# A change to a kernel

A Trainium2 kernel in Tile. Each change is traced through the code before it is run; then its result is given, and at the end why.

## The inputs

From the reference program:

~~~python
D_MODEL = 1024
BATCH = 1
SEQ = 256
DEPTH = 2
DEC_BATCH = 8
DEC_SEQ = 4
PAST_LEN = 2048
PAGE_SIZE = 128
N_MIXERS = 2
N_GDN_LAYERS = (DEPTH + 1) // 2
N_SSM_LAYERS = DEPTH // 2
CONV_WIDTH = 4
EPS = 1e-6
GDN_QK_HEADS = 8
GDN_V_HEADS = 16
GDN_HEAD_DIM = 128
GDN_QK_DIM = GDN_QK_HEADS * GDN_HEAD_DIM
GDN_V_DIM = GDN_V_HEADS * GDN_HEAD_DIM
GDN_CONV_DIM = 2 * GDN_QK_DIM + GDN_V_DIM
GDN_PROJ = GDN_CONV_DIM + GDN_V_DIM + 2 * GDN_V_HEADS
GDN_CHUNK = 64
SSM_D_INNER = 2 * D_MODEL
SSM_HEAD_DIM = 64
SSM_HEADS = SSM_D_INNER // SSM_HEAD_DIM
SSM_GROUPS = 4
SSM_STATE = 128
SSM_CONV_DIM = SSM_D_INNER + 2 * SSM_GROUPS * SSM_STATE
SSM_PROJ = SSM_D_INNER + SSM_CONV_DIM + SSM_HEADS
SSM_CHUNK = 64
FFN_HIDDEN = ((-(-8 * D_MODEL // 3) + 255) // 256) * 256
kernel_name = "hybrid_gdn_ssd_adaln_decode_step"
~~~

The reference program's inputs, by name, type and shape:

~~~text
x_prompt: float32 [1, 256, 1024]
x_sample: float32 [8, 4, 1024]
c_prompt: float32 [1, 1024]
c_sample: float32 [8, 1024]
state_gdn: float32 [1, 8, 16, 128, 128]
state_gdn_conv: float32 [1, 8, 3, 4096]
state_ssm: float32 [1, 8, 32, 64, 128]
state_ssm_conv: float32 [1, 8, 3, 3072]
w_mod: float32 [2, 1024, 6144]
b_mod: float32 [2, 6144]
norm_mix: float32 [2, 1024]
norm_ffn: float32 [2, 1024]
norm_final: float32 [1024]
gdn_w_in: float32 [1, 1024, 6176]
gdn_conv_w: float32 [1, 4, 4096]
gdn_a_log: float32 [1, 16]
gdn_dt_bias: float32 [1, 16]
gdn_norm: float32 [1, 128]
gdn_w_out: float32 [1, 2048, 1024]
ssm_w_in: float32 [1, 1024, 5152]
ssm_conv_w: float32 [1, 4, 3072]
ssm_conv_b: float32 [1, 3072]
ssm_a_log: float32 [1, 32]
ssm_dt_bias: float32 [1, 32]
ssm_d: float32 [1, 32]
ssm_norm: float32 [1, 2048]
ssm_w_out: float32 [1, 2048, 1024]
ffn_w_gate_up: float32 [2, 1024, 5632]
ffn_w_down: float32 [2, 2816, 1024]
~~~

## The kernel

This version passes the check below. Parts that the changes do not touch are left out, as marked.

~~~python
from contextlib import ExitStack, contextmanager
import concourse.bass as bass
import concourse.tile as tile
from concourse import mybir
from concourse._compat import with_exitstack
F32 = mybir.dt.float32
F32R = mybir.dt.float32r
I32 = mybir.dt.int32
AF = mybir.ActivationFunctionType
ALU = mybir.AluOpType
ADD, SUB, MUL, MIN, MAX = ALU.add, ALU.subtract, ALU.mult, ALU.min, ALU.max
P = 128
NP_ = 256
NS = 32
NT = NP_ + NS
NB = 8
DM = 1024
KD = DM // P
# ... lines 19 to 22 left out
def tile_hybrid_step(ctx: ExitStack, tc: tile.TileContext, I, O):
    nc = tc.nc
    V, S, G, T, SY = nc.vector, nc.scalar, nc.gpsimd, nc.tensor, nc.sync
    const = ctx.enter_context(tc.tile_pool(name="const", bufs=1))
    wp = ctx.enter_context(tc.tile_pool(name="wp", bufs=1))
    psd = ctx.enter_context(tc.tile_pool(name="psd", bufs=3, space=bass.MemoryType.PSUM))
    psm = ctx.enter_context(tc.tile_pool(name="psm", bufs=2, space=bass.MemoryType.PSUM))
    half = []
    pss = ctx.enter_context(tc.tile_pool(name="pss", bufs=1, space=bass.MemoryType.PSUM))
    dram = ctx.enter_context(tc.tile_pool(name="dram", bufs=1, space=bass.MemoryType.DRAM))
    def pm(shape, name, tag="f"):
        if tag == "m" and half:
            if len(half) == 1:
                half.append(psm.tile([P, 512], F32, tag="m", name=name))
                t = half[1][:, 0:256]
            else:
                t = half.pop()[:, 256:512]
        else:
            t = psm.tile([P, 512], F32, tag=tag, name=name)
        n = 1
        for s in shape[1:]:
            n *= s
        v = t[:shape[0], :n]
        if len(shape) == 3:
            v = v.rearrange("p (a b) -> p a b", a=shape[1])
        elif len(shape) == 4:
            v = v.rearrange("p (a b c) -> p a b c", a=shape[1], b=shape[2])
        return v
    def mm(out, lhsT, rhs, start=True, stop=True):
        return T.matmul(out, lhsT=lhsT, rhs=rhs, start=start, stop=stop)
    def burst(calls):
        first = calls[0]()
        with tc.issue_after(first.ins), tc.high_priority(offset=4000):
# ... lines 56 to 59 left out
    def tt(out, a, b, op):
        V.tensor_tensor(out=out, in0=a, in1=b, op=op)
    def ts(out, a, s1, s2, o0, o1=ALU.bypass):
        V.tensor_scalar(out=out, in0=a, scalar1=s1, scalar2=s2, op0=o0, op1=o1)
    def act(out, a, f, bias=0.0, scale=1.0, accum=None):
        if accum is None:
            return S.activation(out=out, in_=a, func=f, bias=bias, scale=scale)
        else:
            return S.activation(out=out, in_=a, func=f, bias=bias, scale=scale, accum_out=accum)
    def cp(out, a):
        S.activation(out=out, in_=a, func=AF.Copy)
    ident = const.tile([P, P], F32, name="ident")
    ones = const.tile([P, P], F32, name="ones")
# ... lines 73 to 78 left out
    def sel(ap, pattern, base, cm, op=ALU.is_ge, fill=0.0):
        G.affine_select(out=ap, in_=ap, pattern=pattern, compare_op=op, fill=fill, base=base,
# ... lines 81 to 83 left out
    csT = const.tile([P, KD, 32], F32, name="csT")
    G.memset(csT, 0.0)
    G.memset(ones, 1.0)
# ... lines 87 to 105 left out
    x = const.tile([P, KD, NT], F32, name="x")
    hh = const.tile([P, KD, NT], F32R, name="hh")
    hl = const.tile([P, KD, NT], F32R, name="hl")
    vT = [const.tile([P, P], F32, name=f"vT{i}") for i in range(4)]
    bmodT = vT[0][:, 0:96].rearrange("p (l s k) -> p l s k", l=2, s=6)
    nmix = lambda l: vT[0][:, 96 + 8 * l:104 + 8 * l]
    nffn = lambda l: vT[0][:, 112 + 8 * l:120 + 8 * l]
    nfin = vT[2][:, 120:128]
    cwg = vT[1].rearrange("p (w r) -> p w r", w=4)
    cws = vT[2][:, 0:120].rearrange("p (w r) -> p w r", w=5)
    nwssm = vT[3][:, 0:16]
    nwg = vT[3][:, 16:17]
    def raw_tile(name):
# ... lines 119 to 129 stand in the diff
                burst([lambda q=q, k=k, r=r_: mm(pmod[32 * q:32 * q + 32, :], csT[:, k, :], r[:, 256 * q:256 * q + 256],
# ... lines 131 to 137 stand in the diff
        pt = pm([P, 2, P], "pt")
        for h in range(2):
            T.transpose(pt[:, h, :], mt[:, h * P:(h + 1) * P], ident)
        tt(m.rearrange("p (q h) r -> p h q r", h=2),
           pt.rearrange("p h (q r) -> p h q r", q=4)[:, :, :, 0:9],
           bmodT[:, l, s, :].rearrange("p (q h) -> p h q", h=2).unsqueeze(3).to_broadcast([P, 2, 4, 9]), ADD)
        if s in (1, 4):
            nw = nmix(l) if s == 1 else nffn(l)
            stt(m, m, 1.0, nw.unsqueeze(2).to_broadcast([P, KD, 9]), ADD, MUL)
        yield
    mod = {(l, s): const.tile([P, KD, 9], F32, name=f"modT{l}{s}") for l in range(2) for s in range(6)}
    todo = []
    def queue_mods(l, ss_):
        for s in ss_:
            todo.append(mod_steps(l, s, mod[l, s]))
    done = [0]
    def fill(n=1):
        while n > 0 and todo:
            try:
                next(todo[0])
                n -= 1
                done[0] += 1
            except StopIteration:
                todo.pop(0)
    def ensure(rounds):
        fill(8 * rounds - done[0])
    neaS = const.tile([P, 32], F32, name="neaS")
    lnw = const.tile([P, 1], F32, name="lnw")
    class Norm:
        def add(self, k):
            if k == 0:
                self.acc = wp.tile([P, NT], F32, tag="acc", name="acc", bufs=1)
                act(self.acc, x[:, k, :], AF.Square)
                return
            sq = sqt("sq")
            act(sq, x[:, k, :], AF.Square)
            if k < KD - 1:
                tt(self.acc, self.acc, sq, ADD)
# ... lines 176 to 178 left out
            self.ss = pm([P, NT], "ss", "f" if half else "m")
            mm(self.ss, ones, self.acc, stop=False)
            self.mm = mm(self.ss, ones, sq, start=False)
        def rstd(self):
            r = wp.tile([P, NT], F32, tag="rs", name="rs", bufs=1)
# ... lines 184 to 186 left out
        def apply(self, A, B, u=None, W=None, c0=0, at=()):
            r = None if u is not None else self.rstd()
            t = sqt("hs")[:, 0:256].rearrange("p (k t) -> p k t", k=KD)
            t4 = t.rearrange("p k (b t) -> p k b t", t=4)
            xs = (x if u is None else u)[:, :, NP_:NT].rearrange("p k (b t) -> p k b t", t=4)
            bc = lambda a: a[:, :, 1:9].unsqueeze(3).to_broadcast([P, KD, NB, 4])
            tt(t4, xs, bc(A), MUL)
            if u is None:
                tt(t, t, r[:, NP_:NT].unsqueeze(1).to_broadcast([P, KD, NS]), MUL)
            tt(t4, t4, bc(B), ADD)
            cp(hh[:, :, NP_:NT], t)
            tt(hl[:, :, NP_:NT], t, hh[:, :, NP_:NT].bitcast(F32), SUB)
            for k in range(KD):
                for i, a_ in enumerate(at):
                    if a_ == k:
                        load_early(W, c0, 4 * i, 4)
                if u is None:
                    v = sqt("hu")[:, 0:NP_]
                    stt(v, x[:, k, 0:NP_], A[:, k, 0:1], r[:, 0:NP_], MUL, MUL)
                    h = act(hh[:, k, 0:NP_], v, AF.Identity, bias=B[:, k, 0:1])
                    last = stt(hl[:, k, 0:NP_], v, B[:, k, 0:1], hh[:, k, 0:NP_].bitcast(F32), ADD, SUB)
                else:
                    v = u[:, k, 0:NP_]
                    ts(v, v, A[:, k, 0:1], B[:, k, 0:1], MUL, ADD)
                    cp(hh[:, k, 0:NP_], v)
                    tt(hl[:, k, 0:NP_], v, hh[:, k, 0:NP_].bitcast(F32), SUB)
            if u is None:
                self.after = [h, last]
        @contextmanager
        def behind(self):
            with tc.issue_after(self.after[0].ins), tc.issue_after(self.after[1].ins), \
                    tc.issue_after(self.mm.ins):
                yield
    def residual(k, ps, gt):
        stt(x[:, k, 0:NP_], ps[:, 0:NP_], gt[:, k, 0:1], x[:, k, 0:NP_], MUL, ADD)
        u = wp.tile([P, NS], F32, tag="ru", name="ru", bufs=2)
        tt(u.rearrange("p (b t) -> p b t", t=4), ps[:, NP_:NT].rearrange("p (b t) -> p b t", t=4),
           gt[:, k, 1:9].unsqueeze(2).to_broadcast([P, NB, 4]), MUL)
        tt(x[:, k, NP_:NT], x[:, k, NP_:NT], u, ADD)
    def chunk_load(W, c0, k0, nk, off=100):
        r = raw_tile("rw")
        n = nk * 256
        SY.dma_start(r[:, :n].rearrange("p (k c) -> p k c", c=256),
                     W[k0 * P:(k0 + nk) * P, c0:c0 + 256].rearrange("(k p) c -> p k c", p=P))
        wh = wp.tile([P, 1024], F32R, tag="wh", name="wh", bufs=4)
        wl = wp.tile([P, 1024], F32R, tag="wl", name="wl", bufs=2)
        with tc.high_priority(offset=off):
            cp(wh[:, :n], r[:, :n])
            tt(wl[:, :n], r[:, :n], wh[:, :n].bitcast(F32), SUB)
        return wh, wl
    early = {}
    def load_early(W, c0, k0, nk):
        early[c0, k0] = chunk_load(W, c0, k0, nk, 0)
    def dense_chunk(ps, W, c0, k0, nk, kr, xh, xl):
        wh, wl = early.pop((c0, k0), None) or chunk_load(W, c0, k0, nk)
        for m in range(2):
            for k in range(nk):
                o = k * 256 + m * P
                kk = k0 + k
# ... lines 246 to 249 left out
    def dense_g(ps, W, c0, nK, xh, xl):
        ps.extend(psd.tile([P, NT], F32, tag="d", name="pd") for _ in range(2))
        for k0 in range(0, nK, 4):
            yield from dense_chunk(ps, W, c0, k0, min(4, nK - k0), (0, nK), xh, xl)
# ... lines 254 to 274 left out
    def mix(a, na, b, nb):
        j = 0
        for i in range(na):
            next(a, None)
            yield
            while (j + 1) * na <= (i + 1) * nb:
                next(b, None)
                j += 1
                yield
        yield from a
        yield from b
    def take(g, n):
        for _ in range(n):
            next(g, None)
            yield
    def mods(n):
        for _ in range(n):
            fill(1)
# ... lines 293 to 296 left out
    def plan(text, kinds):
        gens, n = [], 0
        for w in text.split():
            make, steps = kinds[w[0]]
            gens.append(make(int(w[1:])))
            n += steps or int(w[1:])
        return chain_gens(*gens), n
    def load32(W, c0):
        r = raw_tile("rw32")
        rv = r[:, :KD * 32].rearrange("p (k c) -> p k c", c=32)
        SY.dma_start(rv, W[:, c0:c0 + 32].rearrange("(k p) c -> p k c", p=P))
        wh = wp.tile([P, 1024], F32R, tag="wh", name="wh32", bufs=4)
        wl = wp.tile([P, 1024], F32R, tag="wl", name="wl32", bufs=2)
        G.memset(wh.bitcast(F32), 0.0)
        G.memset(wl.bitcast(F32), 0.0)
        whv = wh.rearrange("p (k c) -> p k c", c=P)
        wlv = wl.rearrange("p (k c) -> p k c", c=P)
        cp(whv[:, :, 0:32], rv)
        tt(wlv[:, :, 0:32], rv, whv[:, :, 0:32].bitcast(F32), SUB)
        return whv, wlv
    def dense32(W, c0, xh, xl):
        ps = psd.tile([P, NT], F32, tag="d", name="pd")
        whv, wlv = early.pop((c0, 32), None) or load32(W, c0)
        for k in range(KD):
            mm(ps, whv[:, k, :], xh[:, k, :], start=(k == 0), stop=False)
            mm(ps, wlv[:, k, :], xh[:, k, :], start=False, stop=False)
            mm(ps, whv[:, k, :], xl[:, k, :], start=False, stop=(k == KD - 1))
# ... lines 324 to 329 left out
    def newton_rsqrt(sp, out, a, n, nm):
        y = sp.tile([P, n], F32, tag=nm + "y", name="ny")
        u = sp.tile([P, n], F32, tag=nm + "u", name="nu")
        ts(y.bitcast(I32), a.bitcast(I32), -0.5, 1597463007.0, MUL, ADD)
# ... lines 334 to 394 left out
            o = sp.tile([P, 4, 32], F32, tag="cvo", name="cvo", bufs=2)
# ... lines 396 to 440 left out
    bteA = const.tile([P, 4], F32, name="bteA")
    elS = const.tile([P, 4, 4, NB], F32, name="elS")
    kqs = const.tile([P, 2, 2, 4, NS], F32, name="kqs")
    epA = const.tile([P, 2, 2, P], F32, name="epA")
# ... lines 445 to 463 left out
    def gdn(gt1, nrm):
        W = I["gdn_w_in"][0]
        gst = ExitStack()
        half.append(0)
        gp = gst.enter_context(tc.tile_pool(name="gp", bufs=1))
        sp = gst.enter_context(tc.tile_pool(name="gsp", bufs=2))
# ... lines 470 to 580 left out
        def z_pair(j):
            r, q = j // 4, j % 4
            ps = []
            yield from dense_g(ps, W, 4096 + j * 256, KD, hh, hl)
            zs = sp.tile([P, 2, 256], F32, tag="zs", name="zs", bufs=4)
            for e in range(2):
                gate(ps[e], zs[:, e, :], zsm[:, r, e, q, :])
            zss[j] = zs
            yield
# ... lines 590 to 603 left out
        def v_pair(j):
# ... lines 605 to 608 left out
            for e in range(2):
                vf.append(sp.tile([P, 256], F32, tag="kf", name="vf"))
# ... lines 611 to 638 left out
        with tc.tile_pool(name="gp1", bufs=1) as p1:
# ... lines 640 to 655 left out
            def k_pair(p_):
# ... lines 657 to 659 left out
                for m in range(2):
                    j = 2 * p_ + m
                    kf.append(sp.tile([P, 256], F32, tag="kf", name="kf"))
# ... lines 663 to 752 left out
        def pre(j):
# ... lines 754 to 760 left out
            for c in range(2):
                for e in range(2):
                    ts(PP[:, c, e, :], PP[:, c, e, :], nb[:, c, 2 * j + e:2 * j + e + 1], 0.0, ADD, MIN)
            act(PP, PP, AF.Exp)
            pres[j] = (PP, U, Kd)
            for c in range(2):
# ... lines 767 to 772 left out
                gx = lambda x: GM[:, x:x + 1, :].to_broadcast([P, 2, P])
# ... lines 774 to 788 left out
                for o in (32, 64, 96):
# ... lines 790 to 793 left out
                    tt(U[:, c, :, o:], yd[:, c, :, o:], p[:, :, o:], SUB)
                    v = U[:, c]
                yield
        def scan(j):
            vt, zs = vts.pop(j), zss.pop(j)
            PP, U, Kd = pres.pop(j)
# ... lines 800 to 803 left out
            for c in range(2):
# ... lines 805 to 835 left out
                for e in range(2):
                    act(junk, o[:, c, e, :], AF.Square, accum=oss[:, c, e:e + 1])
# ... lines 838 to 840 left out
            rsel = lambda a: a[:, j:16:8].unsqueeze(2).to_broadcast([P, 2, 2])
            tt(oss, oss, rsel(rq2), MUL)
            f4 = lambda a: a.rearrange("p a b -> p (a b)")
            ts(f4(oss), f4(oss), 1.0 / P, EPS, MUL, ADD)
            newton_rsqrt(p2, f4(rr), f4(oss), 4, "n4")
            tt(rr, rr, rsel(rq), MUL)
            for c in range(2):
                for e in range(2):
                    ts(o[:, c, e, :], o[:, c, e, :], rr[:, c, e:e + 1], None, MUL)
# ... lines 850 to 861 left out
            tt(ol[:, :, 0:NP_], zs, oh[:, :, 0:NP_].bitcast(F32), SUB)
            ogt[j] = (oh, ol)
            yield
        def sample(r):
# ... lines 866 to 872 left out
            gx = lambda x: GM[:, x:x + 1, :].to_broadcast([P, 2, P])
# ... lines 874 to 903 left out
            tt(epA[:, r], t2, p, SUB)
            po = apply_n([cb[:, e, :] for e in range(2)], epA[:, r])
# ... lines 906 to 908 left out
            for e in range(2):
                act(junk, qo[:, e, :], AF.Square, accum=oss[:, e:e + 1])
            ts(oss, oss, rq2[:, 16 + r:17 + r], 1.0 / P, MUL, MUL)
            ts(oss, oss, EPS, None, ADD)
            rr = p2.tile([P, 2], F32, tag="srr", name="srr")
            newton_rsqrt(p2, rr, oss, 2, "n2")
            ts(rr, rr, rq[:, 16 + r:17 + r], None, MUL)
            pO = pm([P, 2, P], "spO")
            for e in range(2):
                ts(qo[:, e, :], qo[:, e, :], rr[:, e:e + 1], None, MUL)
# ... lines 919 to 923 left out
        def sample_out(r, qs):
            for q in qs:
                oh, ol = ogt[4 * r + q]
                og = zsm[:, r, :, q, :]
                cp(oh[:, :, NP_:NT], og)
                tt(ol[:, :, NP_:NT], og, oh[:, :, NP_:NT].bitcast(F32), SUB)
# ... lines 930 to 937 left out
        proj = out_proj(I["gdn_w_out"][0], ((0, 8), (8, 16)), 16, OV(0), OV(1), gt1, nrm)
        run = lambda g: [None for _ in g]
        run(pre(0))
        fk = dict(v=(v_pair, 7), z=(z_pair, 5), m=(mods, 0), s=(sample, 9), p=(lambda n: take(proj, n), 0),
                  o=(lambda n: sample_out(n // 100, range(n // 10 % 10, n % 10)), 1))
        for j, (line, more) in enumerate((
                ("v2 m4 v3", 3),
                ("v4 m1 m3 z4", 6),
                ("m4 s0 v5", -2),
                ("m2 z5 v6", -1),
                ("v7 z6 m1 o004", 1),
                ("z7 p4 m1 s1", 0),
                ("m4 p5", 3),
                ("p1 o102 m3 p6 m1 o123", -1))):
            fl, n = plan(line, fk)
            weave((scan(j), 14), (pre(j + 1) if j < 7 else None, 13), (fl, n + more))
        cv.flush()
        run(sample_out(1, range(3, 4)))
        ensure(3)
# ... lines 957 to 962 stand in the diff
        ah = fp.tile([P, KF, NT], F32R, name="ah")
        al = fp.tile([P, KF, NT], F32R, name="al")
        W, WD = I["ffn_w_gate_up"][l], I["ffn_w_down"][l]
        def main():
            for p_ in range(KF // 2):
                pg, pu, gs = [], [], []
                yield from dense_g(pg, W, p_ * 256, KD, hh, hl)
                for m in range(2):
                    t = fp.tile([P, NT], F32, tag="gs", name="gs", bufs=4)
                    act(t, pg[m], AF.Silu)
                    gs.append(t)
                yield from dense_g(pu, W, FFN + p_ * 256, KD, hh, hl)
                for m in range(2):
                    k = 2 * p_ + m
                    t = gs[m]
                    tt(t, t, pu[m], MUL)
                    cp(ah[:, k, :], t)
                    tt(al[:, k, :], t, ah[:, k, :].bitcast(F32), SUB)
            yield from out_proj(WD, ((0, KF),), KF, ah, al, gt2, nrm)
        work = late(fst)
        with prev.behind():
            next(work)
# ... lines 985 to 990 stand in the diff
    def pattern(lp, src, outs, coefs, n, nm, vw=None):
        t = late_tile(lp, nm)
        h_ = t[:, 0:n]
        cp(h_, src)
        vw = vw or (lambda a: a)
        for i, (o, (c_, m_)) in enumerate(zip(outs, coefs)):
# ... lines 997 to 1004 stand in the diff
            sel(selB[:, q, :].rearrange("p (b s t) -> p b s t", s=4, t=4), [[-4, NB], [0, 4], [-1, 4]], -32 * q, 1,
                ALU.not_equal, 1.0)
        kB = late_tile(lp, "kB").bitcast(F32).rearrange("p (j x) -> p j x", j=8)
        for r in range(2):
            G.tensor_copy(kB[:, 4 * r:4 * r + 4, :].rearrange("p j (b s t) -> p (j b) s t", s=4, t=4),
                          kqs[:, r, 0].rearrange("p q (b t) -> p (q b) t", t=4).unsqueeze(2).to_broadcast([P, 32, 4, 4]))
        KB = [lp.tile([P, 8 * P], F32R, name=f"KB{v}") for v in range(2)]
        for h2 in range(2):
            pk = pm([P, 4, P], "lk")
            for i in range(4):
                T.transpose(pk[:, i, :], kB[:, 4 * h2 + i, :], ident)
            pattern(lp, pk.rearrange("p a b -> p (a b)"), [KB[v][:, 512 * h2:512 * h2 + 512] for v in range(2)],
                    [(cK[:, v:v + 1], mK[:, v:v + 1]) for v in range(2)], 512, "lk")
        ddA = late_tile(lp, "ddA")[:, 0:512].bitcast(F32).rearrange("p (i x) -> p i x", i=4)
        for i in range(4):
            ts(ddA[:, i, :], epA[:, i // 2, i % 2, :], bteA[:, i:i + 1], None, MUL)
        DB = lp.tile([P, 2, 4, 256], F32R, name="DB")
        for q in range(4):
            pd = pm([P, 512], "ld")
            mm(pd, selB[:, q, :], ddA.rearrange("p a b -> p (a b)"))
            pattern(lp, pd, [DB[:, :, q, :]], [(cD, pat[:, 1:2])], 512, "ld",
                    lambda a: a.rearrange("p (r y) -> p r y", r=2))
        KZ = [lp.tile([P, 8 * P], F32R, name=f"KZ{i}") for i in range(3)]
        for t in KZ:
            G.memset(t.bitcast(F32), 0.0)
        rows = lambda b: slice(32 * (b // 2), 32 * (b // 2) + 32)
        fillz = lambda b: G.tensor_copy(KZ[b % 3][rows(b)], KB[b % 2][rows(b)])
        fillz(0)
        fillz(1)
        yield
        for b in range(NB):
            if b > 0 and b + 1 < NB:
                if b >= 2:
                    G.memset(KZ[(b + 1) % 3][rows(b - 2)].bitcast(F32), 0.0)
                fillz(b + 1)
            for r in range(2):
                s0 = late_tile(lp, "s0u").bitcast(F32)
                s0v = s0.rearrange("p (h v) -> p h v", h=8)
                SY.dma_start(s0v, I["state_gdn"][0, b, 8 * r:8 * r + 8].rearrange("h k v -> k h v"))
                for q2 in range(2):
                    pu = pm([P, 4, P], "lu")
                    for i in range(2):
                        q = 2 * q2 + i
                        mm(pu[:, 2 * i:2 * i + 2, :].rearrange("p e v -> p (e v)"),
                           KZ[b % 3][:, (4 * r + q) * P:(4 * r + q + 1) * P], DB[:, r, q, :])
# ... lines 1050 to 1054 left out
    def ssm(gt1, nrm):
        W = I["ssm_w_in"][0]
        gst = ExitStack()
        gp = gst.enter_context(tc.tile_pool(name="sp0", bufs=1))
        yh = gp.tile([P, 16, NT], F32R, name="yh")
        yl = gp.tile([P, 16, NT], F32R, name="yl")
        dtb = gp.tile([P, 32], F32, name="sdtb")
        SY.dma_start(dtb, I["ssm_dt_bias"][0].partition_broadcast(P))
        Dp = gp.tile([P, 16], F32, name="Dp")
        Dr = gp.tile([P, 32], F32, name="Dr")
        SY.dma_start(Dr, I["ssm_d"][0].partition_broadcast(P))
# ... lines 1066 to 1070 left out
        zsA = kqs.rearrange("p r x q t -> p (r x) q t")
# ... lines 1072 to 1080 left out
        sp = gst.enter_context(tc.tile_pool(name="sp1", bufs=2))
# ... lines 1082 to 1084 left out
        f2 = lambda a: a.rearrange("p a b -> p (a b)")
        f3 = lambda a: a.rearrange("p a b c -> p (a b c)")
        def decays():
            pdt = dense32(W, 5120, hh, hl)
            room = [sp.tile([P, 2, 384], F32, tag="sD", name="dec", bufs=3).rearrange("p e t -> p (e t)")
                    for _ in range(2)]
# ... lines 1091 to 1093 left out
                def tile(shape, dtype=F32, tag=None, name=None):
                    i = 0 if at_[0] + shape[1] <= 768 else 1
                    o = at_[i]
                    at_[i] += shape[1]
                    return room[i][0:shape[0], o:o + shape[1]]
            dtT = Carve.tile([32, 512])
            cp(dtT[:, 0:NP_], pdt[0:32, 0:NP_])
            cp(dtT[:, 256:384].rearrange("p (q t) -> p q t", q=4),
               pdt[0:32, NP_:NT].unsqueeze(1).to_broadcast([32, 4, NS]))
            cp(dtT[:, 384:512].rearrange("p (b s t) -> p b s t", s=4, t=4),
               pdt[0:32, NP_:NT].rearrange("p (b t) -> p b t", t=4).unsqueeze(2).to_broadcast([32, NB, 4, 4]))
# ... lines 1105 to 1108 left out
            tt(dt, ptd, dtb.unsqueeze(1).to_broadcast([P, 4, 32]), ADD)
            softplus(Carve, f2(dt), 128, "ss")
            tt(la, dt, neaS.unsqueeze(1).to_broadcast([P, 4, 32]), MUL)
            for q in range(4):
                s = slice(32 * q, 32 * q + 32)
# ... lines 1114 to 1145 left out
            mm(f2(plast), lastS, f2(cum))
            tt(te, plast, cum, SUB)
            ts(c01, te[:, 0, :], -1.0, None, MUL)
# ... lines 1149 to 1153 left out
        def group_rstd(pn, n):
            u = sp.tile([P, 2], F32, tag="gru", name="gru")[:, :n]
            r = sp.tile([P, 2], F32, tag="grr", name="grr")[:, :n]
            ts(u, pn[:, 0:n], 0.25 / 512, EPS, MUL, ADD)
            newton_rsqrt(sp, r, u, n, f"gr{n}")
            d = sqt("dg")[:, 0:n * P]
            for c in range(n):
                ts(d[:, c * P:(c + 1) * P], ident, r[:, c:c + 1], None, MUL)
            mm(pn[:, 256:256 + n * P], ones, d)
            return pn[:, 256:256 + n * P]
        cv = Conv(sp, cws, I["state_ssm_conv"][0], 24, O[5][0, 0], O[9][0], True)
        def bc_pair(p_):
            ps = []
            yield from dense_g(ps, W, 4096 + p_ * 256, KD, hh, hl)
# ... lines 1168 to 1180 left out
        def x_pair(g, h2):
            if h2 == 0:
                xfs[g] = sp.tile([P, 4, NP_], F32, tag="xf", name="xf")
                xts[g] = sp.tile([P, 2, 4, P], F32, tag="xt", name="xt")
            xf, xt = xfs[g], xts[g]
            ps = []
            yield from dense_g(ps, W, 2048 + (4 * g + 2 * h2) * P, KD, hh, hl)
            for m in range(2):
                pp = 2 * h2 + m
                at = cv.block(ps[m], 4 * g + pp)
                cv.silu(at, xf[:, pp, :], xsA[:, pp, g, :])
                yield
            px = pm([P, 2, 2, P], "pxt")
            for m in range(2):
                for c in range(2):
                    T.transpose(px[:, c, m, :], xf[:, 2 * h2 + m, c * P:(c + 1) * P], ident)
            hs_ = 8 * g + 4 * h2
            for c in range(2):
                tt(xt[:, c, 2 * h2:2 * h2 + 2, :].rearrange("p k (e y) -> p (k e) y", e=2),
                   px[:, c].rearrange("p k (e y) -> p (k e) y", e=2),
                   dt[:, c, hs_:hs_ + 4].unsqueeze(2).to_broadcast([P, 4, 64]), MUL)
            yield
        def z_pair(g, h2):
            ps = []
            yield from dense_g(ps, W, (4 * g + 2 * h2) * P, KD, hh, hl)
            zf = sp.tile([P, 2, NP_], F32, tag="zf", name="zf", bufs=4)
            for m in range(2):
                gate(ps[m], zf[:, m, :], zsA[:, 2 * h2 + m, g, :])
            zfs[g, h2] = zf
            yield
        def prep(g):
            for pp in range(4):
                D = sp.tile([P, 2, 384], F32, tag="sD", name="D", bufs=3)
                h0 = 8 * g + 2 * pp
# ... lines 1215 to 1221 left out
                Ds[g, pp] = D
                yield
        def core(g, pt="m"):
            xf, xt = xfs.pop(g), xts.pop(g)
            CBm = epA.rearrange("p r e t -> p (r e) t")[:, 0:3, :]
            pcb = pm([P, 3, P], "pcb", pt)
            mm(f2(pcb[:, 0:2, :]), BC[:, g, 0:P], BC[:, 4 + g, :])
            mm(pcb[:, 2, :], BC[:, g, P:NP_], BC[:, 4 + g, P:NP_])
            yield
            tt(CBm[:, 0:3:2, :], pcb[:, 0:3:2, :], triU.unsqueeze(1).to_broadcast([P, 2, P]), MUL)
            V.tensor_copy(CBm[:, 1, :], pcb[:, 1, :])
            for pp in range(4):
                D = Ds.pop((g, pp))
                tt(D, D, f2(CBm).unsqueeze(1).to_broadcast([P, 2, 384]), MUL)
                py = pm([P, NP_], "py", pt)
                for e in range(2):
                    s = slice(64 * e, 64 * e + 64)
                    mm(py[s, :], xt[:, 0, pp, s], D[:, e, 0:256], stop=False)
                for e in range(2):
                    s = slice(64 * e, 64 * e + 64)
                    mm(py[s, P:], xt[:, 1, pp, s], D[:, e, 256:384], start=False)
                yield
                blk = 4 * g + pp
                stt(xf[:, pp, :], xf[:, pp, :], Dp[:, blk:blk + 1], py, MUL, ADD)
                tt(xf[:, pp, :], xf[:, pp, :], zfs[g, pp // 2][:, pp % 2, :], MUL)
                if pp == 0:
                    sq = sp.tile([P, NP_], F32, tag="sqa", name="sqa", bufs=1)
                    act(sq, xf[:, pp, :], AF.Square)
                else:
                    s1 = sqt("ssq")[:, 0:NP_]
                    act(s1, xf[:, pp, :], AF.Square)
                    tt(sq, sq, s1, ADD)
                yield
            pn = pm([P, 512], "spn", pt)
            for c in range(2):
                mm(pn[:, c:c + 1], sq[:, c * P:(c + 1) * P], ones[:, 0:1])
            xv = xt.rearrange("p c k (e y) -> p c (k e) y", e=2)
            for c in range(2):
                tt(xv[:, c], xv[:, c], te[:, c, 8 * g:8 * g + 8].unsqueeze(2).to_broadcast([P, 8, 64]), MUL)
            r = group_rstd(pn, 2)
            pst = pm([P, 4, P], "pst", pt)
            for pp in range(4):
                for c in range(2):
                    mm(pst[:, pp, :], xt[:, c, pp, :], Bt[:, c, g, :], start=(c == 0), stop=(c == 1))
# ... lines 1266 to 1269 left out
            for pp in range(4):
                blk = 4 * g + pp
                stt(xf[:, pp, :], xf[:, pp, :], nwssm[:, blk:blk + 1], r, MUL, MUL)
                cp(yh[:, blk, 0:NP_], xf[:, pp, :])
                tt(yl[:, blk, 0:NP_], xf[:, pp, :], yh[:, blk, 0:NP_].bitcast(F32), SUB)
                yield
        pyo = []
        def s0_products():
            kms = sp.tile([P, 1024], F32, tag="skms", name="skms", bufs=1)
            G.memset(kms, 0.0)
            masked_blocks(kms, BCs[:, 1])
            pyo.append(pss.tile([P, 512], F32, tag="s", name="pyo"))
            for b in range(NB):
                hs = []
                for h2 in range(2):
                    h0 = raw_tile("h0")
                    SY.dma_start(h0.rearrange("p (k n) -> p k n", k=8),
                                 I["state_ssm"][0, b, 16 * h2:16 * h2 + 16].rearrange("(k e) p n -> (e p) k n", e=2))
                    for gi in range(2):
                        s = slice(512 * gi, 512 * gi + 512)
# ... lines 1290 to 1293 left out
                        cp(h0[:, s], f2(pt))
                        hs.append(h0[:, s])
# ... lines 1296 to 1299 left out
        kg = lambda a: a.rearrange("p (g k) -> p k g", k=4).unsqueeze(3).to_broadcast([P, 4, 4, NS])
        scb_ = []
        def sample_decays():
            cbs = sp.tile([P, 1024], F32, tag="skms", name="scbs", bufs=1).rearrange("p (i t) -> p i t", i=8)
            scb_.append(cbs)
            SY.dma_start(cbs, cumsd[:].partition_broadcast(P))
            yield
            for i in range(8):
                ts(cbs[:, i, :], cbs[:, i, :], cumA[:, i:i + 1], 0.0, SUB, MIN)
            act(cbs, cbs, AF.Exp)
            yield
        def sample():
            cbs = scb_[0]
            pcb = pm([P, P], "apcb")
            mm(pcb, f2(BCs[:, 0]), f2(BCs[:, 1]))
# ... lines 1315 to 1319 left out
            for pp in range(4):
                T.transpose(pxa[:, pp, :], f2(xsA[:, pp]), ident)
            xtA = sp.tile([P, 512], F32, tag="hT", name="xtA")
            cp(xtA, f2(pxa))
# ... lines 1324 to 1328 left out
            yA = sp.tile([P, 512], F32, tag="hT", name="yA")
            tt(yA.rearrange("p (h y) -> p h y", h=8), pyo[0].rearrange("p (h y) -> p h y", h=8),
               ecA.unsqueeze(2).to_broadcast([P, 8, 64]), MUL)
            tt(yA, yA, py, ADD)
            pyT = pm([P, 4, P], "pyT")
            for pp in range(4):
                T.transpose(pyT[:, pp, :], yA[:, pp * P:(pp + 1) * P], ident)
            yield
            y1 = sp.tile([P, 4, 4, NS], F32, tag="so", name="y1s", bufs=1)
# ... lines 1338 to 1374 stand in the diff
                  (prep(g) if g < 4 else None, np_), (side if m else None, m + smore))
        cv.flush()
# ... lines 1377 to 1382 stand in the diff
        bB = late_tile(lp, "bB")[:, 0:512].bitcast(F32).rearrange("p (j x) -> p j x", j=4)
        G.tensor_copy(bB.rearrange("p j (b s t) -> p (j b) s t", s=4, t=4),
                      BCs[:, 0].rearrange("p q (b t) -> p (q b) t", t=4).unsqueeze(2).to_broadcast([P, 32, 4, 4]))
        pk = pm([P, 4, P], "lb")
        for i in range(4):
            T.transpose(pk[:, i, :], bB[:, i, :], ident)
        BB = lp.tile([P, 4, 2, P], F32R, name="BB")
        pattern(lp, pk.rearrange("p a b -> p (a b)"), [BB[:, :, v, :] for v in range(2)],
                [(cK[:, v:v + 1], mK[:, v:v + 1]) for v in range(2)], 512, "lb",
                lambda a: a.rearrange("p (g n) -> p g n", g=4))
        XB = lp.tile([P, 4, 512], F32R, name="XB")
        for g in range(4):
            xt_ = late_tile(lp, "xB").bitcast(F32)
# ... lines 1396 to 1403 left out
            tt(xw, px, dtwB[:, 8 * g:8 * g + 8].unsqueeze(2).to_broadcast([P, 8, 64]), MUL)
            pattern(lp, xw.rearrange("p a b -> p (a b)"), [XB[:, g, :]], [(cD, pat[:, 1:2])], 512, "lx")
        yield
        for bq in range(4):
            for h2 in range(2):
                hv, Bz = [], []
                for g in (2 * h2, 2 * h2 + 1):
                    t = lp.tile([P, 2 * P], F32R, tag="Bz", name="Bz", bufs=3)
                    act(t, BB[:, g].rearrange("p v n -> p (v n)").bitcast(F32), AF.Copy, scale=mB[:, bq:bq + 1])
                    Bz.append(t)
                for v in range(2):
                    t = late_tile(lp, "h0u").bitcast(F32).rearrange("p (k n) -> p k n", k=8)
                    SY.dma_start(t, I["state_ssm"][0, 2 * bq + v, 16 * h2:16 * h2 + 16].rearrange(
                        "(k e) p n -> (e p) k n", e=2))
                    hv.append(t)
                for k2 in range(4):
                    pu = pm([P, 2, 2, P], "lsu")
                    for i in range(2):
                        k = 2 * k2 + i
                        g, pp = 2 * h2 + k // 4, k % 4
                        mm(pu[:, i].rearrange("p v n -> p (v n)"), XB[:, g, pp * P:(pp + 1) * P], Bz[k // 4])
                    for i in range(2):
                        k = 2 * k2 + i
                        g, pp = 2 * h2 + k // 4, k % 4
                        for v in range(2):
                            o = 8 * g + 2 * bq + v
                            stt(hv[v][:, k, :], hv[v][:, k, :], elP[:, pp, o:o + 1], pu[:, i, v, :], MUL, ADD)
# ... lines 1431 to 1435 left out
    nrm = Norm()
    with tc.tile_pool(name="boot", bufs=1) as bp:
        cin = bp.tile([9, DM], F32, name="cin")
        SY.dma_start(cin[0:1], I["c_prompt"])
        SY.dma_start(cin[1:9], I["c_sample"])
        act(cin, cin, AF.Silu)
        pc = pm([P, KD, 32], "pc")
        for k in range(KD):
            T.transpose(pc[:, k, 0:9], cin[:, k * P:(k + 1) * P], ident[:9, :9])
        cp(csT[:, :, 0:9], pc[:, :, 0:9])
        fill(2)
        vr = [bp.tile([P, P], F32, name=f"vr{i}") for i in range(4)]
        rw = lambda a: a.rearrange("(r c) -> r c", c=P)
        SY.dma_start(vr[0][0:96], I["b_mod"].rearrange("l (r c) -> (l r) c", c=P))
        SY.dma_start(vr[0][96:112], I["norm_mix"].rearrange("l (r c) -> (l r) c", c=P))
        SY.dma_start(vr[0][112:128], I["norm_ffn"].rearrange("l (r c) -> (l r) c", c=P))
        for i, n in enumerate((P, P, NS)):
            t = bp.tile([P, DM], F32, name=f"xt{i}")
            src = I["x_prompt"][0, i * P:(i + 1) * P, :] if i < 2 else I["x_sample"].rearrange("b t d -> (b t) d")
# ... lines 1455 to 1460 left out
            if i < 2:
                fill(2)
# ... lines 1463 to 1465 left out
        fill(4)
        for k in range(KD):
            nrm.add(k)
        r = nrm.rstd()
        xr = bp.tile([P, KD, NT], F32, name="xr")
        for k in range(KD):
            tt(xr[:, k, :], x[:, k, :], r, MUL)
        SY.dma_start(vr[1], I["gdn_conv_w"].rearrange("o w (r c) -> (o w r) c", c=P))
        SY.dma_start(vr[2][0:96], I["ssm_conv_w"].rearrange("o w (r c) -> (o w r) c", c=P))
        SY.dma_start(vr[2][96:120], I["ssm_conv_b"].rearrange("o (r c) -> (o r) c", c=P))
        SY.dma_start(vr[2][120:128], rw(I["norm_final"]))
        SY.dma_start(vr[3][0:16], I["ssm_norm"].rearrange("o (r c) -> (o r) c", c=P))
        SY.dma_start(vr[3][16:17], I["gdn_norm"])
# ... lines 1479 to 1482 left out
        for t in (vT[1], vT[2][:, 0:120], vT[3][:, 0:17]):
            ts(t, t, 0.5, None, MUL)
        ensure(2)
        early[6144, 32] = load32(I["gdn_w_in"][0], 6144)
        nrm.apply(mod[0, 1], mod[0, 0], xr, I["gdn_w_in"][0], 1024, ())
    gt1, sh2, sc2, gt2 = [mod[0, s] for s in (2, 3, 4, 5)]
    nrm = Norm()
    gdn(gt1, nrm)
    half.clear()
    nrm.apply(sc2, sh2, None, I["ffn_w_gate_up"][0], 0, (0,))
    c2 = ctx.enter_context(tc.tile_pool(name="const2", bufs=1))
# ... lines 1494 to 1497 left out
    pat = c2.tile([P, 3], F32, name="pat")
    cK = c2.tile([P, 2], F32, name="cK")
    mK = c2.tile([P, 2], F32, name="mK")
    cD = c2.tile([P, 1], F32, name="cD")
    with tc.tile_pool(name="boot2", bufs=1) as bp:
# ... lines 1503 to 1509 left out
        V.tensor_copy(pat, pp_[:, :, 0])
        mD = pat[:, 1:2]
        ts(cD, mD, -2.0, 1.0, MUL, ADD)
        pv2 = bp.tile([P, 2], F32, name="pv2")
        ts(pv2[:, 0:1], pat[:, 2:3], -1.0, 1.0, MUL, ADD)
        V.tensor_copy(pv2[:, 1:2], pat[:, 2:3])
        cl = bp.tile([P, 1], F32, name="cl")
        ts(cl, pat[:, 0:1], -2.0, 1.0, MUL, ADD)
        ts(cK, pv2, cl, None, MUL)
        ts(mK, pv2, pat[:, 0:1], None, MUL)
    xsA = c2.tile([P, 4, 4, NS], F32, name="xsA")
    dtwB = c2.tile([P, 32], F32, name="dtwB")
    elP = c2.tile([P, 4, 32], F32, name="elP")
    BCs = c2.tile([P, 2, 4, NS], F32, name="BCs")
    mods1 = [mod[1, s] for s in range(6)]
# ... lines 1525 to 1536 stand in the diff
            self.w = fin.tile([P, DM], F32, name="nfb")
            SY.dma_start(self.w, I["norm_final"].partition_broadcast(P))
            self.y = [fin.tile([P, DM], F32, name=f"y{i}") for i in range(3)]
            self.ss = fin.tile([P, 3, 6], F32, name="fss")
            G.memset(self.ss, 1.0)
            G.memset(self.ss[:, :, 5], EPS)
        def add(self, k):
            if k % 2 == 0 and k < 6:
                return
            k0, c = (k - 1, k // 2) if k < 6 else (k, k - 3)
            w = (k + 1 - k0) * P
            for i, n in enumerate((P, P, NS)):
                p_ = pm([P, 256], "fa", "m" if i == 2 else "f")
                for m in range(k + 1 - k0):
                    T.transpose(p_[:n, m * P:(m + 1) * P], x[:, k0 + m, i * P:i * P + n], ident)
                act(sqt("fjunk")[:n, 0:w], p_[:n, 0:w], AF.Square, scale=DM ** -0.5, accum=self.ss[:n, i, c:c + 1])
                tt(self.y[i][:n, k0 * P:k0 * P + w], p_[:n, 0:w], self.w[:n, k0 * P:k0 * P + w], MUL)
        def finish(self):
# ... lines 1555 to 1557 left out
            newton_rsqrt(fin, r, a, 3, "nf")
            for i, n in enumerate((P, P, NS)):
                dst = O[0][0, i * P:(i + 1) * P, :] if i < 2 else O[1].rearrange("b t d -> (b t) d")
                for h, s in enumerate((slice(0, 512), slice(512, DM)) if i < 2 else (slice(0, DM),)):
                    y = self.y[i][:n, s]
                    if h == 1:
                        act(y, y, AF.Copy, scale=r[:n, i:i + 1])
                    else:
                        ts(y, y, r[:n, i:i + 1], None, MUL)
# ... lines 1567 to 1573 stand in the diff
        'gdn_norm', 'gdn_w_out', 'ssm_w_in', 'ssm_conv_w', 'ssm_conv_b', 'ssm_a_log', 'ssm_dt_bias', 'ssm_d',
        'ssm_norm', 'ssm_w_out', 'ffn_w_gate_up', 'ffn_w_down']
_OUTS = [(1, 256, 1024), (8, 4, 1024), (1, 1, 16, 128, 128), (1, 1, 3, 4096), (1, 1, 32, 64, 128), (1, 1, 3, 3072),
         (1, 8, 16, 128, 128), (1, 8, 3, 4096), (1, 8, 32, 64, 128), (1, 8, 3, 3072)]
def kernel(**inputs):
    import numpy as _np
    import concourse.bacc as _bacc
    import concourse.tile as _tile
    from concourse import mybir as _mybir
    from concourse.bass_utils import run_bass_kernel_spmd as _run
    nc = _bacc.Bacc("TRN2", target_bir_lowering=False, num_devices=1)
    arrays, I, O = {}, {}, []
    for name in _INS:
        a = _np.ascontiguousarray(inputs[name])
        arrays[f"in_{name}_dram"] = a
        I[name] = nc.dram_tensor(f"in_{name}_dram", a.shape, _mybir.dt.from_np(a.dtype), kind="ExternalInput").ap()
    for i, shape in enumerate(_OUTS):
        O.append(nc.dram_tensor(f"out_{i}_dram", shape, _mybir.dt.float32, kind="ExternalOutput").ap())
    with _tile.TileContext(nc) as tc:
        tile_hybrid_step(tc, I, O)
    r = _run(nc, [arrays], core_ids=[0])
    return tuple(r.results[0][f"out_{i}_dram"] for i in range(len(_OUTS)))
~~~

## The check

Each version is built for the chip and then run in the instruction-level simulator with its race detector on. The run must end, and the outputs must be finite and agree with the reference within bounds. A version can fail by a data race, a semaphore race, a deadlock, NaN or inf, wrong values, a read of memory that it has not written, or a refusal by the build. The simulator fills memory that was never written with NaN and refuses most reads of bytes that still belong to an earlier tile. Tile gives a tile its slot at its first write; tiles of one tag take their slots in the order in which the code first writes them, while other ready work may be reordered; a deadlock over slots is found when the kernel is built.

## Change 1, to the kernel above

~~~diff
--- before.py
+++ after.py
@@ -119,11 +119,12 @@
         return wp.tile([P, 1024], F32, tag="raw", name=name, bufs=6)
     def sqt(name):
         return wp.tile([P, NT], F32, tag="sq", name=name, bufs=3)
+    spare = []
     def mod_steps(l, s, m):
         pmod = pss.tile([P, 256], F32, tag="s", name=f"mod{l}{s}")
         rs_ = []
         for k in range(KD):
-            r = raw_tile(f"wm{l}{s}{k}")
+            r = spare.pop(0)() if spare else raw_tile(f"wm{l}{s}{k}")
             SY.dma_start(r, I["w_mod"][l, k * P:(k + 1) * P, s * DM:(s + 1) * DM])
             rs_.append(r)
             if k % 2:
@@ -131,7 +132,7 @@
                                                  start=(k == 1), stop=(k == KD - 2))
                        for k, r_ in ((k, rs_[1]), (k - 1, rs_[0])) for q in range(4)])
                 rs_.clear()
-            if k < KD - 1:
+            if k:
                 yield
         mt = sqt("mt")[:, 0:256]
         cp(mt, pmod)
@@ -957,6 +958,11 @@
         run(proj)
         ensure(6)
         gst.close()
+    def hold(nrm, tiles):
+        spare.extend(tiles)
+        fill(3)
+        with tc.issue_after(nrm.mm.ins):
+            fill(4)
     def ffn(l, gt2, prev, nrm, late, n_late, n_mods):
         fst = ExitStack()
         fp = fst.enter_context(tc.tile_pool(name=f"ffn{l}", bufs=1))
@@ -985,6 +991,11 @@
         fill(n_mods[0])
         n_mods[1] = n_mods[1] if l == 0 else 96 - done[0]
         weave((main(), 136), (work, n_late), (mods(n_mods[1]), n_mods[1] + n_mods[2]) if n_mods[1] > 0 else (None, 0))
+        if l == 0:
+            ensure(8)
+            early[5120, 32] = load32(I["ssm_w_in"][0], 5120)
+            load_early(I["ssm_w_in"][0], 4096, 0, 4)
+            hold(nrm, [lambda: late_tile(lps[0], "wms").bitcast(F32)] * 4)
         fst.close()
     def late_tile(lp, name):
         return lp.tile([P, 1024], F32R, tag="st", name=name, bufs=4)
@@ -997,8 +1008,10 @@
             u = (late_tile(lp, nm + "u")[:, 0:n] if i else t[:, n:2 * n]).bitcast(F32)
             act(u, src, AF.Copy, scale=m_)
             stt(o, vw(h_.bitcast(F32)), c_, vw(u), MUL, ADD)
+    lps = []
     def late_gdn(fst):
         lp = fst.enter_context(tc.tile_pool(name="lateg", bufs=1))
+        lps.append(lp)
         selB = lp.tile([P, 4, P], F32, name="selB")
         G.memset(selB, 0.0)
         for q in range(4):
@@ -1338,37 +1351,40 @@
             tt(y1, xsA, kg(Dp), MUL)
             tt(f3(y1), f3(y1), f2(pyT), ADD)
             yield
-            tt(f3(y1), f3(y1), f3(zsA), MUL)
             sq = sp.tile([P, 4, P], F32, tag="hT", name="sqs")
-            act(f2(sq), f3(y1), AF.Square)
-            pn = pm([P, 512], "apn")
-            for pp in range(4):
-                mm(pn[:, 0:1], sq[:, pp, :], ones[:, 0:1], start=(pp == 0), stop=(pp == 3))
-            yield
-            r = group_rstd(pn, 1)
-            tt(y1, y1, kg(nwssm), MUL)
+            G.memset(sq[:, :, 96:P], 0.0)
+            yv = lambda a: a[:, :, NP_:NT].rearrange("p (g k) t -> p k g t", k=4)
             y1k = y1.rearrange("p k g t -> p k (g t)")
-            tt(y1k, y1k, r.unsqueeze(1).to_broadcast([P, 4, P]), MUL)
-            yv = lambda a: a[:, :, NP_:NT].rearrange("p (g k) t -> p k g t", k=4)
-            cp(yv(yh), y1)
-            tt(yv(yl), y1, yv(yh).bitcast(F32), SUB)
-            yield
+            for g0, g1 in ((0, 3), (3, 4)):
+                gs, cs = slice(g0, g1), slice(32 * g0, 32 * g1)
+                tt(y1[:, :, gs], y1[:, :, gs], zsA[:, :, gs], MUL)
+                act(sq[:, :, cs], y1k[:, :, cs], AF.Square)
+                pn = pm([P, 512], "apn")
+                for pp in range(4):
+                    mm(pn[:, 0:1], sq[:, pp, :], ones[:, 0:1], start=(pp == 0), stop=(pp == 3))
+                yield
+                r = group_rstd(pn, 1)
+                tt(y1[:, :, gs], y1[:, :, gs], kg(nwssm)[:, :, gs], MUL)
+                tt(y1k[:, :, cs], y1k[:, :, cs], r[:, cs].unsqueeze(1).to_broadcast([P, 4, 32 * (g1 - g0)]), MUL)
+                cp(yv(yh)[:, :, gs], y1[:, :, gs])
+                tt(yv(yl)[:, :, gs], y1[:, :, gs], yv(yh)[:, :, gs].bitcast(F32), SUB)
+                yield
         s0 = s0_products()
         seq = chain_gens
-        fill(4)
+        fill(1)
         weave((decays(), 6), (seq(*[bc_pair(p_) for p_ in range(4)]), 29), (mods(4), 18))
         smp_ = sample()
         proj = out_proj(I["ssm_w_out"][0], ((0, 12), (12, 16)), 16, yh, yl, gt1, nrm)
         kinds = dict(x=(lambda n: x_pair(n // 10, n % 10), 7), z=(lambda n: z_pair(n // 10, n % 10), 5), m=(mods, 0),
                      s=(lambda n: take(s0, n), 0), D=(lambda n: sample_decays(), 2), S=(lambda n: take(smp_, n), 0),
                      p=(lambda n: take(proj, n), 0),
-                     Z=(lambda n: mix(z_pair(n // 100, n // 10 % 10), 5, take(smp_, n % 10), n % 10), 9))
+                     Z=(lambda n: mix(z_pair(n // 100, n // 10 % 10), 5, take(smp_, n % 10), n % 10), 11))
         for g, (line, more, side, smore, nc_, np_, tag) in enumerate((
                 ("z01 z00 x00 x01", 3, "m8", 8, 0, 8, "m"),
                 ("z11 x10 x11 z10", 5, "s28", 2, 13, 23, "f"),
                 ("x20 x21 z21 z20", 0, "s13 D2", 4, 16, 7, "m"),
-                ("x30 x31 Z304 z31 S9", 0, "", 0, 17, 9, "m"),
-                ("p24", 0, "m8", 12, 15, 0, "f"))):
+                ("x30 x31 Z306 z31 S5", 0, "", 0, 17, 9, "m"),
+                ("p24", 0, "m4", 12, 15, 0, "f"))):
             main, n = plan(line, kinds)
             side, m = plan(side, kinds)
             weave((core(g - 1, tag) if g else None, nc_), (main, n + more),
@@ -1377,6 +1393,11 @@
         for _ in proj:
             pass
         ensure(11)
+        for k0 in (0, 4):
+            load_early(I["ffn_w_gate_up"][1], 0, k0, 4)
+        flat = lambda t: t.rearrange("p a b c -> p (a b c)")
+        hold(nrm, [lambda: f2(sp.tile([P, 4, NP_], F32, tag="xf", name="wmx"))] * 2 +
+             [lambda: flat(sp.tile([P, 2, 4, P], F32, tag="xt", name="wmt"))] * 2)
         gst.close()
     def late_ssm(fst):
         lp = fst.enter_context(tc.tile_pool(name="lates", bufs=1))
@@ -1525,12 +1546,10 @@
     prev, nrm = nrm, Norm()
     ffn(0, gt2, prev, nrm, late_gdn, 36, [6, 10, 9])
     sh1, sc1, gt1, sh2, sc2, gt2 = mods1
-    ensure(8)
-    early[5120, 32] = load32(I["ssm_w_in"][0], 5120)
-    nrm.apply(sc1, sh1, None, I["ssm_w_in"][0], 4096, (0,))
+    nrm.apply(sc1, sh1)
     nrm = Norm()
     ssm(gt1, nrm)
-    nrm.apply(sc2, sh2, None, I["ffn_w_gate_up"][1], 0, (4,))
+    nrm.apply(sc2, sh2)
     fin = ctx.enter_context(tc.tile_pool(name="fin", bufs=1))
     class Final:
         def __init__(self):
@@ -1567,7 +1586,7 @@
                     SY.dma_start(dst[:, s], y)
     prev, nrm = nrm, Final()
     final[0] = nrm
-    ffn(1, gt2, prev, nrm, late_ssm, 36, [6, 0, 9])
+    ffn(1, gt2, prev, nrm, late_ssm, 36, [0, 0, 9])
     nrm.finish()
 _INS = ['x_prompt', 'x_sample', 'c_prompt', 'c_sample', 'state_gdn', 'state_gdn_conv', 'state_ssm', 'state_ssm_conv',
         'w_mod', 'b_mod', 'norm_mix', 'norm_ffn', 'norm_final', 'gdn_w_in', 'gdn_conv_w', 'gdn_a_log', 'gdn_dt_bias',
~~~

### Trace

1. The diff in order.
 - `mod_steps`: the raw tile may come from `spare`; the yield moves from `if k < KD - 1` to `if k`. It touches tag "raw" (bufs=6) and `pmod` in pool `pss`, tag "s", bufs=1.
 - `hold`: queues four spare tiles, then `fill(3)`, then `fill(4)` alone behind `nrm.mm`.
 - `ffn` for l == 0: `ensure(8)`, `load32`, one `load_early`, and `hold` over tag "st" (bufs=4) of the `lateg` pool, kept in `lps`.
 - `sample` in `ssm`: the gated norm tail is split into groups 0..2 and group 3, with `sq`, `pn`, `y1`, `yh` and `yl`.
 - `ssm` counts: `fill(4)` becomes `fill(1)`, Z gets 11, `Z304 ... S9` becomes `Z306 ... S5`, and the last side becomes "m4".
 - `ssm` end: two `load_early` calls, and `hold` over tags "xf" and "xt".
 - Top level: `apply` loses its early loads; the second `ffn` gets `[0, 0, 9]`.

2. Steps of one `mod_steps`. Before: yields at k=0..6 and one at the end, 8 in all. After: yields at k=1..7 and one at the end, again 8. The first call now does k=0, k=1 and the first burst; call 2 is k=2, call 3 is k=3, calls 4 to 7 are k=4..7, and call 8 runs `cp(mt, pmod)` and the transposes. `rs_` holds two entries at each odd k, so the burst indices stand. `fill` does not count a StopIteration. Closed.

3. Does `hold` use exactly four spares? Starting on a round boundary, `fill(3)` covers k=0..3, which is four pops; `fill(4)` covers k=4..7 with `raw_tile`. `ensure(6)` at the end of `gdn` gives 48; in `ffn` 0, `fill(6)` gives 54, and mods(10) gives 64, so `ensure(8)` adds nothing and the boundary holds. After `hold`, `done` is 71. The "st" tiles are [P,1024] F32R viewed as F32, the size the DMA needs, and there are four slots. "xf" [P,4,256] and "xt" [P,2,4,128] flatten to 1024 and have two slots each under `bufs=2`. The bursts that read them are issued inside `hold`, before the pool closes. `nrm.mm` is set by `add(7)` in the projection that precedes. Closed.

4. Early weights. `load32` plus one chunk hold two of four "wh" and two of two "wl". `dense32` pops key (5120, 32) first and `bc_pair(0)` pops (4096, 0) next, in the same order. At the end of `ssm`, keys (0, 0) and (0, 4) are two chunks and `dense_g` of `ffn` 1 pops both first. Fits.

5. The split `sample`. `G.memset(sq[:, :, 96:P], 0.0)` covers the columns the first trip leaves, and `act(sq[:, :, cs], ...)` writes 0..95, so the `pn` matmuls read written bytes. In the first trip row 96 and up of `pn` give a value that `r[:, cs]` never uses. The second trip writes 96..127 and reads all. GpSimd touches only SBUF here; each `tt` has one PSUM input at most. Let Y be the calls up to the `y1` yield. The old `Z304` ran 4 calls before `z31` wrote `zsA` for group 3, so Y is at least 4; with 6 calls the new code reaches at most Y+2, which is the end of groups 0..2. Total Y+4 against 11 calls: enough if Y is at most 7; some yields are in lines left out. Nothing printed contradicts it.

6. Totals of mods over `ssm`. Old: 64 + 4 + 4 + 8 + 8 = 88. New: 71 + 1 + 4 + 8 + 4 = 88, so `ensure(11)` adds nothing. `hold` then makes 95, and `ffn` 1 gets `96 - 95 = 1` step, which writes `mod[1,5]` well before `out_proj` reads `gt2`. The total agrees; the positions between need their own check, since `pss` has one slot.

7. Where do rounds stand when `pyo` is first written? `pyo.append(pss.tile([P, 512], F32, tag="s", name="pyo"))` shares tag "s", bufs=1, with `pmod`. `s0_products` runs in "s28" of line g=1 and "s13" of g=2; `sample` reads `pyo[0]` in line g=3. Old count before g=1: 64+4 = 68, mods(4) gives 72, "m8" gives 80, which is ten whole rounds, so no `pmod` was open. The old final "m8" was the whole of round 11, after `pyo` was read.

8. New count: 71, `fill(1)` gives 72, mods(4) gives 76, "m8" of g=0 gives 84. That is ten rounds and 4 calls of the eleventh. Round 11 has taken the "s" slot, since its first call issues the burst at k=1, and k=0..4 are loaded. Its remaining calls, k=5, 6, 7 and `cp(mt, pmod)`, are issued only by "m4" of line g=4, after the whole of `s0_products` and its reader. No mods stand in the lines g=1, 2 or 3.

9. Can reordering still save it? `pyo` gets its slot only once `pmod` of round 11 is released, which needs `cp(mt, pmod)`, which needs the bursts of k=5 and k=7, which need their DMAs into `raw_tile`; `spare` is empty by then. Tag "raw" has six slots, first written in code order. Before k=5 come the `h0 = raw_tile("h0")` tiles of `s0_products`: 8 values of b times 2 is 16 tiles, beside weight chunks. Each `h0` is overwritten by `cp(h0[:, s], f2(pt))` and put in `hs`, whose use stands in the lines left out at 1296 to 1299. Those four lines are the only place in `s0_products` that can fill `pyo`, which `sample` later reads through `yA`, and `hs` has no other purpose.

10. So the chain closes: `pyo` waits for `pmod` to be released; `pmod` waits for raw tiles of k=5..7; those stand behind sixteen `h0` tiles in a six-slot tag; each `h0` waits for products into `pyo`. After at most six `h0` tiles no raw slot becomes free. The weight chunks of `x20` and later lines also stand behind them. Hoisting ready work does not break it, because the order of first writes inside tag "raw" is fixed.

11. Remaining place: the end-of-`ssm` `hold` starts at 88, a round boundary, so it would be sound if reached.

12. Forecast: the counts of spare tiles, early weights and the split norm close. The single "s" slot does not: round 11 is left half done across the life of `pyo`, and with the raw tiles this forms a cycle on every schedule, so a slot deadlock at build time is expected. The remaining doubt is the unseen use of `hs`.

Verdict before the run: it deadlocks (chance of passing: 6 in 100).

### Result

The version deadlocked.

~~~text
DeadlockException: Deadlock detected!
Tile scbs_10282 (needed by I-10283, InstDMACopy from kernel.py::1318) is waiting for a slot of tag 'skms' of pool 'sp1' (bufs=1); all of that tag's slots are held by skms_9213.
Tile rw_9521 (needed by I-9522, InstDMACopy from kernel.py::230) is waiting for a slot of tag 'raw' of pool 'wp' (bufs=6); all of that tag's slots are held by h0_9218, h0_9274, h0_9347, h0_9403, h0_9487, wm144_8986.
Tile pyo_9217 (needed by I-9318, InstMatmult from kernel.py::52) is waiting for a slot of tag 's' of pool 'pss' (bufs=1); all of that tag's slots are held by mod14_8883.
Tile cvo_10516 (needed by I-10517, InstMemset from kernel.py::397) is waiting for a slot of tag 'cvo' (without tag= or offset=, a tile's tag is its name) of pool 'sp1' (bufs=2); all of that tag's slots are held by cvo_9442, cvo_9979.
Tile D_9879 (needed by I-9880, InstDMACopy from kernel.py::1228) is waiting for a slot of tag 'sD' of pool 'sp1' (bufs=3); all of that tag's slots are held by D_9176, D_9398, D_9508.
If the tiles on a line above must be live at the same time, raise bufs= for their tag or give some of them another tag.
  line 1611, in kernel: with _tile.TileContext(nc) as tc:
~~~

## Trying a fix

Step 10 found it: pyo_9217 waits for mod14_8883, round 11's pmod; five h0 tiles and wm144_8986, its unpaired k=4 tile, hold the six "raw" slots. The "m8" of g=0 ends at 84; a repair must reach 80 there and still 88 after g=4.

~~~diff
--- before.py
+++ after.py
@@ -1381,9 +1381,9 @@
                      Z=(lambda n: mix(z_pair(n // 100, n // 10 % 10), 5, take(smp_, n % 10), n % 10), 11))
         for g, (line, more, side, smore, nc_, np_, tag) in enumerate((
-                ("z01 z00 x00 x01", 3, "m8", 8, 0, 8, "m"),
+                ("z01 z00 x00 x01", 3, "m4", 8, 0, 8, "m"),
                 ("z11 x10 x11 z10", 5, "s28", 2, 13, 23, "f"),
                 ("x20 x21 z21 z20", 0, "s13 D2", 4, 16, 7, "m"),
                 ("x30 x31 Z306 z31 S5", 0, "", 0, 17, 9, "m"),
-                ("p24", 0, "m4", 12, 15, 0, "f"))):
+                ("p24", 0, "m8", 12, 15, 0, "f"))):
             main, n = plan(line, kinds)
             side, m = plan(side, kinds)
~~~

The counts become 71, 72, 76, 80, then 88: no pmod is open while pyo lives, and round 11 runs whole in g=4, as before the change. ensure(11) adds nothing and hold still starts on a round boundary. Round 10 is split at 76, but its k=4 tile finds its partner in g=0. The remaining risk is a fault the deadlock hid, in the split sample with its left-out yields or in the hold over "xf" and "xt". Chance of passing: 85 in 100.

The patched version passed the check.

The run confirms that a whole round before `s0_products` removes the deadlock, and that no second fault was hidden for the check; the patched version was not run on a chip. The patch cures the fault. Its price is four mod steps moved from line g=0 to g=4, where "m8" returns. "must reach 80 there and still 88" is too strict: 88 before g=1 would also close round 11, and `ensure(11)` would supply missing steps.

## Why change 1 failed

A tag with one slot serves one tile at a time, and Tile keeps the first writes of a tag in code order. `pmod` and `pyo` share such a tag, so `pyo` waits until the round of `mod_steps` that took the slot is finished. The rest of that round may stand later in the code only if it can run without anything that waits for `pyo`. Here its raw tiles for k=5 to 7 stand in tag "raw" behind the `h0` tiles, which stay held while `pyo` waits. Before the change the count at that point was 64+4+4+8 = 80, a whole round, and the last side line held all of the next one.

On a chip. The build stops while the instructions are being ordered, so no program exists and nothing reaches a chip.

The trace in hindsight. Right outcome, by the real cause. Steps 7 and 8 decided it and hold. The counts of steps 6 to 8 agree with a recount. Steps 9 and 10 rested on left-out lines for the use of `hs`; the message supports them, since `h0` tiles are stuck while `pyo` waits, but does not show that use. Step 10's bound of six `h0` tiles holds; the actual figure was five, because step 8's open round kept one raw tile for k=4. Step 11's remark on the second `hold` is borne out by the patched version, which starts it at 88 and passes. Step 5's Y is still unseen, and the patched version keeps those lines.

To carry over. When steps of a generator that holds a one-slot tile are moved between lines of a schedule, count the steps up to each other user of that tag. Where the count does not end on a whole round, check that the remaining steps of the round can run without anything that waits for that user, tiles in shared tags included. A count that ends on a whole round, with no round open while the other tile lives, is the simple way to be safe; an equal total shows neither.
